# A change to a kernel

A Trainium2 kernel in Tile. Each change is traced through the code before it is run; then its result is given, and at the end why.

## The inputs

From the reference program:

~~~python
D_MODEL = 1024
BATCH = 1
SEQ = 256
DEPTH = 4
N_MIXERS = 3
MOBA_HEADS = 8
MOBA_HEAD_DIM = D_MODEL // MOBA_HEADS
MOBA_BLOCK = 256
MOBA_TOPK = 3
MOBA_Q_BLOCK = 64
SCONV_WIDTH = 3
GDN_HEADS = 8
GDN_HEAD_DIM = D_MODEL // GDN_HEADS
GDN_CONV_WIDTH = 4
GDN_CHUNK = 64
FFN_DIM = 2816
FFN_CONV_WIDTH = 3
NORM_EPS = 1e-6
NEG_INF = -1e30
N_MOBA = (DEPTH + 2) // 3
N_SCONV = (DEPTH + 1) // 3
N_GDN = DEPTH // 3
kernel_name = 'hybrid_moba_shortconv_gdn_convffn'
_drawn_inputs = setup_inputs
def setup_inputs(seed: int = 0) -> dict:
    key = jax.random.key(seed)
    ks = jax.random.split(key, 24)
    f32 = jnp.float32
    d = D_MODEL
    def dense(k, shape):
        return jax.random.normal(k, shape, f32) * (shape[-2] ** -0.5)
    def gain(k, shape):
        return 1.0 + 0.02 * jax.random.normal(k, shape, f32)
    def conv(k, shape):
        return jax.random.normal(k, shape, f32) * (shape[-2] ** -0.5)
    dt = jnp.exp(jax.random.uniform(ks[14], (N_GDN, GDN_HEADS), f32, math.log(1e-3), math.log(1e-1)))
    return {
        'x': jax.random.normal(ks[0], (BATCH, SEQ, d), f32),
        'mix_norm': gain(ks[1], (DEPTH, d)),
        'ffn_norm': gain(ks[2], (DEPTH, d)),
        'final_norm': gain(ks[3], (d,)),
        'moba_w_qkv': dense(ks[4], (N_MOBA, d, 3 * d)),
        'moba_w_o': dense(ks[5], (N_MOBA, d, d)),
        'sconv_w_in': dense(ks[6], (N_SCONV, d, 3 * d)),
        'sconv_conv': conv(ks[7], (N_SCONV, SCONV_WIDTH, d)),
        'sconv_w_out': dense(ks[8], (N_SCONV, d, d)),
        'gdn_w_in': dense(ks[9], (N_GDN, d, 4 * d + 2 * GDN_HEADS)),
        'gdn_conv': conv(ks[10], (N_GDN, GDN_CONV_WIDTH, 3 * d)),
        'gdn_a_log': jnp.log(jax.random.uniform(ks[11], (N_GDN, GDN_HEADS), f32, 1.0, 16.0)),
        'gdn_dt_bias': dt + jnp.log(-jnp.expm1(-dt)),
        'gdn_norm': gain(ks[12], (N_GDN, GDN_HEAD_DIM)),
        'gdn_w_o': dense(ks[13], (N_GDN, d, d)),
        'ffn_w_up': dense(ks[15], (DEPTH, d, 2 * FFN_DIM)),
        'ffn_conv': conv(ks[16], (DEPTH, FFN_CONV_WIDTH, 2 * FFN_DIM)),
        'ffn_w_down': dense(ks[17], (DEPTH, FFN_DIM, d)),
    }
def setup_inputs(seed=0):
    import zlib
    import numpy as np
    out = dict(_drawn_inputs(seed))
    spreads = {}
    factors = {}
    for name, (base, spread) in spreads.items():
        noise = np.random.default_rng([zlib.crc32(name.encode()), seed]).standard_normal(out[name].shape)
        drawn = base * np.exp(spread * noise) if base else spread * noise
        out[name] = jnp.asarray(drawn.astype(out[name].dtype))
    for name, factor in factors.items():
        out[name] = (out[name] * factor).astype(out[name].dtype)
    return out
~~~

## The kernel

This version passes the check below. Parts that the changes do not touch are left out, as marked.

~~~python
from contextlib import ExitStack
import numpy as np
import concourse.bass as bass
import concourse.tile as tile
from concourse import mybir
from concourse._compat import with_exitstack
F32 = mybir.dt.float32
F32R = mybir.dt.float32r
AF = mybir.ActivationFunctionType
ALU = mybir.AluOpType
PSUM = bass.MemoryType.PSUM
P = 128
D = 1024
T = 256
DEPTH = 4
KB = D // P
H = 8
FFN = 2816
FB = FFN // P
EPS = 1e-6
CH = 8
CW = CH * P
N_MOBA, N_SCONV, N_GDN = 2, 1, 1
G_H = 4
BLK = 32
NB = 5
NM = 6
GDN_FILL = "k0 k1 k2 k3 z0 z1 z2 z3 v0 v1 q0 q1 v2 v3 q2 q3"
WARM = 5
OUT = [slice(0, 1), slice(1, 3), slice(3, 5), slice(5, 7), slice(7, 8)]
TILE = 0.327
LAG = 1.75
L_HEAD, L_SOFTMAX, L_TURN, L_MIX, L_READY = 3.5, 9.0, 1.0, 2.5, 0.5
L_GATES, L_DECAYS, L_KEYS, L_QK, L_V, L_BLOCKS, L_JOIN, L_XI, L_OUT = 6.0, 3.0, 3.5, 7.0, 7.0, 10.0, 9.0, 2.0, 1.5
PV_MIX = 0
PV_FFN = PV_MIX + DEPTH * KB
PV_FIN = PV_FFN + DEPTH * KB
PV_SC = PV_FIN + KB
PV_GC = PV_SC + 3 * KB
PV_FC = PV_GC + 4 * 3 * KB
PV_GN = PV_FC + DEPTH * 3 * 2 * FB
PV_N = PV_GN + 1
C_ID = 0
C_ONE = C_ID + P
C_BASE = C_ONE + P
C_TRI = C_BASE + 3 * P
C_NEG = C_TRI + P
C_ST = C_NEG + P
C_N = C_ST + 2 * H
def constants():
    i = np.arange(P)
    c = np.zeros((P, C_N), np.float32)
    c[:, C_ID:C_ID + P] = np.eye(P)
    c[:, C_ONE:C_ONE + P] = 1.0
    dist0 = i[:, None] - i[None, :]
    dist1 = P + i[:, None] - np.arange(2 * P)[None, :]
    base = np.concatenate([dist0, dist1], 1).astype(np.float32)
    c[:, C_BASE:C_BASE + 3 * P] = np.where(base >= 0, base, 1e33)
    c[:, C_TRI:C_TRI + P] = i[:, None] <= i[None, :]
    c[:, C_NEG:C_NEG + P] = np.where(i[None, :] >= i[:, None], 0.0, -1e30)
    c[:, C_ST:C_ST + 2 * H] = i[:, None] % (2 * H) == np.arange(2 * H)[None, :]
    return c
def plan(n_k, *cuts):
    return [(g, ks) for groups, cut in cuts for ks in (range(cut), range(cut, n_k)) for g in groups if ks]
PAIRS = [(n, n + 1) for n in range(0, KB, 2)]
PLAN_ALL = plan(KB, (PAIRS, KB))
PLAN_HALVES = plan(KB, (PAIRS, KB // 2))
PLAN_DOWN = plan(FB, (PAIRS[:2], FB - 5), (PAIRS[2:3], FB), ([(KB - 2,), (KB - 1,)], FB))
QK_GROUPS = [(0, 1)] + [(h,) for h in range(2, H)]
class Stream:
    RAW, AHEAD, FINE = 4, 5, 4
    def __init__(self, nc, pool, dram, n):
        self.nc, self.pool, self.dram, self.n = nc, pool, dram, n
        self.raw, self.parts = {}, {}
        self.loaded = self.split = self.piece = 0
        self.at = 0
        self.later = []
    def pieces(self, c):
        n = 2 if c < self.FINE else 1
        return [slice(i * CW // n, (i + 1) * CW // n) for i in range(n)]
    def load_piece(self):
        c = self.loaded
        if c < self.n:
            if self.piece == 0:
                self.raw[c] = self.pool.tile([P, CW], F32, name="wraw", bufs=self.RAW)
            s = self.pieces(c)[self.piece]
            self.nc.sync.dma_start(out=self.raw[c][:, s], in_=self.dram[c][:, s])
            self.piece += 1
            if self.piece == len(self.pieces(c)):
                self.loaded, self.piece = c + 1, 0
                if c >= 8 and self.later:
                    out, src = self.later.pop(0)
                    self.nc.sync.dma_start(out=out, in_=src)
    def load(self):
        c = self.loaded
        while self.loaded == c and c < self.n:
            self.load_piece()
    def convert(self):
        c = self.split
        if c < self.n:
# ... lines 101 to 103 left out
            hi = self.pool.tile([P, CW], F32R, name="whi", bufs=self.AHEAD + 1)
            lo = self.pool.tile([P, CW], F32R, name="wlo", bufs=self.AHEAD + 1)
# ... lines 106 to 111 left out
    def take(self, n=1):
        c, o = divmod(self.at, CH)
        if o == 0:
            self.parts.pop(c - 1, None)
            while self.split < min(self.n, c + self.AHEAD):
                self.convert()
        self.at += n
        hi, lo = self.parts[c]
        s = slice(o * P, (o + n) * P)
        return hi[:, s], lo[:, s]
class Weave:
    def __init__(self):
        self.t, self.done, self.steps = 0.0, {}, []
    def set(self, name, lag=0.0):
        self.done[name] = self.t + lag
    def add(self, step):
        self.steps.append([self.t, step])
    def due(self, at):
        return max((self.done.get(n, 1e9) for n in at), default=self.t) if isinstance(at, tuple) else at
    def pump(self):
        while True:
            step = next((s for s in self.steps if self.due(s[0]) <= self.t), None)
            if step is None:
                return
            try:
                cost, wait = next(step[1])
                self.t += cost
                step[0] = wait if isinstance(wait, tuple) else self.t + wait
            except StopIteration:
                self.steps.remove(step)
    def until(self, at):
        while self.due(at) > self.t:
            self.t = min([self.due(at)] + [self.due(s[0]) for s in self.steps])
            assert self.t < 1e9, (at, [s[0] for s in self.steps])
            self.pump()
    def run(self, fill):
        for f in fill:
            if isinstance(f, tuple):
                self.until(f)
            else:
                self.t += f
            self.pump()
        while self.steps:
            self.until(min(self.due(s[0]) for s in self.steps))
            self.pump()
@with_exitstack
def trunk(ctx: ExitStack, tc: tile.TileContext, xT, wstream, pvec, cst, wba, hv, out):
    nc = tc.nc
    V, S, G = nc.vector, nc.scalar, nc.gpsimd
    keep = ctx.enter_context(tc.tile_pool(name="keep", bufs=1))
    wpool = ctx.enter_context(tc.tile_pool(name="wpool", bufs=1))
    psum = ctx.enter_context(tc.tile_pool(name="psum", bufs=1, space=PSUM))
    tmp = ctx.enter_context(tc.tile_pool(name="tmp", bufs=2))
    x = keep.tile([P, KB, T], F32, name="x")
    xht = keep.tile([P, KB, T], F32R, name="xh")
    xlt = keep.tile([P, KB, T], F32R, name="xl")
    xh, xl = [[z[:, k, :] for k in range(KB)] for z in (xht, xlt)]
    pv = keep.tile([P, PV_N], F32, name="pv")
    cs = keep.tile([P, C_N], F32, name="cs")
    xg = []
    half8 = keep.tile([P, 2, 2 * H], F32, name="half8")
    V.memset(half8[:, 0], -0.5)
    V.memset(half8[:, 1], 0.5)
    warm = keep.tile([P, 2 * H], F32, name="warm")
    S.activation(warm, half8[:, 0], AF.Square)
    ws = Stream(nc, wpool, wstream, wstream.shape[0])
    nc.sync.dma_start(out=pv[:, :PV_SC], in_=pvec[:, :PV_SC])
    for k in range(KB):
        nc.sync.dma_start(out=x[:, k], in_=xT[:, k])
        ws.load_piece()
    nc.sync.dma_start(out=cs[:, :C_TRI], in_=cst[:, :C_TRI])
    ws.later = [(pv[:, PV_SC:], pvec[:, PV_SC:]), (cs[:, C_TRI:], cst[:, C_TRI:])]
    class Tensor:
        last = None
        def matmul(self, *a, **k):
            self.last = nc.tensor.matmul(*a, **k)
        def transpose(self, *a, **k):
            self.last = nc.tensor.transpose(*a, **k)
    PE = Tensor()
    idle = keep.tile([P, T], F32, name="idle")
    V.memset(idle, 0.0)
    for _ in range(WARM):
        PE.matmul(psum.tile([P, 512], F32, name="sm", bufs=4)[:, :T], lhsT=idle[:, :P], rhs=idle,
                  start=True, stop=True)
    def after(inst):
        tc.add_manual_dep(inst.ins, PE.last.ins.name, mybir.DependencyInfo(
            mybir.DependencyClass.NoSync, mybir.DependencyReason.SCHED_ONLY), reason="a DMA's latency")
# ... lines 199 to 201 left out
    def bank(tag, bufs=4):
        return psum.tile([P, 512], F32, name=tag, bufs=bufs)
    def col(c):
        return pv[:, c:c + 1]
    sums = []
    def feed(n, gain, square=True):
        xn = x[:, n, :]
        if gain is not None:
            S.activation(xh[n], xn, AF.Copy, scale=col(gain + n))
            V.scalar_tensor_tensor(xl[n], xn, col(gain + n), xh[n].bitcast(F32),
                                   op0=ALU.mult, op1=ALU.subtract)
        if square:
            squares(n, KB - 1 if gain is None else KB)
        if gain is None:
            S.activation(xg[0][:, n, :], xn, AF.Copy, scale=col(PV_FIN + n))
    def squares(n, apart=KB):
        if n == 0:
            sums.clear()
        sq = tmp.tile([P, T], F32, name="sq", bufs=5)
        S.activation(sq, x[:, n, :], AF.Square)
        if 0 < n < apart:
            G.tensor_add(sums[0], sums[0], sq)
        else:
            sums.append(sq)
    wv = Weave()
    ctx.enter_context(tc.manual_schedule(engines={mybir.EngineType.PE}))
    class Norm:
        def steps(self, copy=True):
# ... lines 230 to 238 left out
            ms = tmp.tile([P, 2], F32, name="ms")
            V.tensor_scalar(ms, ps[:, 0:2], 1.0 / D, EPS, op0=ALU.mult, op1=ALU.add)
            self.rt = tmp.tile([P, 2], F32, name="rt")
# ... lines 242 to 248 left out
            if copy:
                self.rb = tmp.tile([P, T], F32, name="rb")
# ... lines 251 to 254 left out
    def product(ps, n, rh, rl):
        for k in range(n):
            wh, wl = ws.take()
            PE.matmul(ps, lhsT=wh, rhs=rh[k], start=(k == 0), stop=False, skip_group_check=True)
            PE.matmul(ps, lhsT=wh, rhs=rl[k], start=False, stop=False, skip_group_check=True)
            PE.matmul(ps, lhsT=wl, rhs=rh[k], start=False, stop=(k == n - 1), skip_group_check=True)
            yield TILE
    def products(pss, ks, n, rh, rl, width=2):
        for k in ks:
            for ps in pss:
                for g in range(width):
                    wh, wl = ws.take()
                    po = ps[:, g * T:(g + 1) * T]
                    first, last = k == 0 and g == 0, k == n - 1
                    PE.matmul(po, lhsT=wh, rhs=rh[k], start=first, stop=False, skip_group_check=True)
                    PE.matmul(po, lhsT=wh, rhs=rl[k], start=False, stop=False, skip_group_check=True)
                    PE.matmul(po, lhsT=wl, rhs=rh[k], start=False, stop=last, skip_group_check=True)
                yield width * TILE
    def pairs(z):
        return z.rearrange("p (g t) -> p g t", g=2)
    def residual(n_k, rh, rl, gain, order, needs=None):
        pss = {}
        for blocks, ks in order:
# ... lines 278 to 288 left out
    def split(dst_h, dst_l, src):
        S.copy(dst_h, src)
        V.tensor_sub(dst_l, src, dst_h.bitcast(F32))
    def conv(y, u, taps):
        S.activation(y, u, AF.Copy, scale=col(taps[0]))
        for d, c in enumerate(taps[1:], 1):
            V.scalar_tensor_tensor(y[:, d:], u[:, :T - d], col(c), y[:, d:], op0=ALU.mult, op1=ALU.add)
    def ffn(l, gain):
        base = PV_FC + l * 3 * 2 * FB
        nm = Norm()
        with tc.tile_pool(name=f"ffn{l}", bufs=1) as pool:
            ah = pool.tile([P, FB, T], F32R, name="ah")
            al = pool.tile([P, FB, T], F32R, name="al")
            def gate(j, ps):
                yield 0, ("norm",)
                u = pool.tile([P, 2, T], F32, name="u", bufs=2)
                V.tensor_mul(u, pairs(ps), nm.rb2)
                y = pool.tile([P, 2, T], F32, name="y", bufs=2)
                for g in range(2):
                    conv(y[:, g, :], u[:, g, :],
                         [base + k * 2 * FB + g * FB + j for k in (2, 1, 0)])
                S.activation(y[:, 0, :], y[:, 0, :], AF.Silu)
                a = pool.tile([P, T], F32, name="a", bufs=2)
                V.tensor_mul(a, y[:, 0, :], y[:, 1, :])
                split(ah[:, j, :], al[:, j, :], a)
            def fill():
                for j in range(FB):
                    ps = bank("mm")
                    yield from products([ps], range(KB), KB, xh, xl)
                    if j == 0:
                        wv.add(nm.steps())
                    wv.add(gate(j, ps))
                yield from residual(FB, [ah[:, j, :] for j in range(FB)], [al[:, j, :] for j in range(FB)],
                                    gain, PLAN_DOWN)
            wv.run(fill())
    def moba(gain):
        scale = P ** -0.5
        nm = Norm()
        with tc.tile_pool(name="moba", bufs=1) as pool:
            rq = pool.tile([P, 2, T], F32, name="rq")
            pT = pool.tile([P, H, 3, P], F32, name="pT")
            v = pool.tile([P, 2, D], F32, name="v")
            oh = pool.tile([P, H, T], F32R, name="oh")
            ol = pool.tile([P, H, T], F32R, name="ol")
            rows = (slice(0, P), slice(P, 3 * P))
            def head(h, ps):
# ... lines 335 to 338 left out
                qk = pool.tile([P, 2, T], F32, name="qk", bufs=2)
                V.tensor_mul(qk, pairs(ps), rq)
                nb = pool.tile([P, 3 * P], F32, name="nb", bufs=2)
# ... lines 342 to 346 left out
                p = pool.tile([P, 3 * P], F32, name="p", bufs=2)
                st = pool.tile([P, 6], F32, name="st", bufs=2)
# ... lines 349 to 401 left out
    def sconv(gain):
        nm = Norm()
        with tc.tile_pool(name="sconv", bufs=1) as pool:
            r2 = pool.tile([P, T], F32, name="r2")
            yh = pool.tile([P, KB, T], F32R, name="yh")
            yl = pool.tile([P, KB, T], F32R, name="yl")
            def gate(j, pcx, pb):
                yield 0, ("norm",)
                if j == 0:
                    V.tensor_mul(r2, nm.rb, nm.rb)
                c = pool.tile([P, T], F32, name="c", bufs=2)
                V.tensor_mul(c, pcx[:, :T], r2)
                V.tensor_mul(c, c, pcx[:, T:])
                y = pool.tile([P, T], F32, name="y", bufs=2)
                conv(y, c, [PV_SC + k * KB + j for k in (2, 1, 0)])
                V.tensor_mul(y, y, nm.rb)
                V.tensor_mul(y, y, pb[:, :T])
                split(yh[:, j, :], yl[:, j, :], y)
            def fill():
                for j in range(KB):
                    pcx, pb = bank("mm"), bank("mm")
                    yield from products([pcx], range(KB), KB, xh, xl)
                    if j == 0:
                        wv.add(nm.steps())
                    yield from product(pb[:, :T], KB, xh, xl)
                    wv.add(gate(j, pcx, pb))
                yield from residual(KB, [yh[:, j, :] for j in range(KB)], [yl[:, j, :] for j in range(KB)], gain,
                                    PLAN_ALL)
            wv.run(fill())
    def gdn(gain):
        nm = Norm()
        NS = 2 * H
        NQ = P // BLK
        with tc.tile_pool(name="gdn", bufs=1) as pool, \
                tc.tile_pool(name="gdn_dram", bufs=1, space=bass.MemoryType.DRAM) as dram:
            wb = pool.tile([P, KB, 2 * H], F32, name="wb")
            hp = pool.tile([P, 2 * H], F32, name="hp")
            nc.sync.dma_start(out=wb, in_=wba)
            nc.sync.dma_start(out=hp, in_=hv)
            ws2 = pool.tile([P, KB, 4 * H], F32R, name="ws2")
            S.copy(ws2[:, :, :2 * H], wb)
            V.tensor_sub(ws2[:, :, 2 * H:], wb, ws2[:, :, :2 * H].bitcast(F32))
            bt = pool.tile([P, 2, H], F32, name="bt")
            g = pool.tile([P, 2, H], F32, name="g")
            gc = pool.tile([P, 3, H], F32, name="gc")
            dl = pool.tile([P, H], F32, name="dl")
            eg = pool.tile([P, H], F32, name="eg")
            neg = pool.tile([P, H], F32, name="neg")
            ln = pool.tile([P, 2, NS], F32, name="ln")
            le = pool.tile([P, 2, NS], F32, name="le")
            rn = pool.tile([P, 2, NS], F32, name="rn")
            sk = pool.tile([P, NS], F32, name="sk")
            sw = pool.tile([P, H], F32, name="sw")
            qq, kk = [pool.tile([P, H, T], F32, name=n) for n in ("qq", "kk")]
            kt = pool.tile([P, H, P], F32, name="kt")
            def big(dt=F32):
                return pool.tile([P, NS, P], dt, name="big", bufs=NB)
            def block():
                return pool.tile([P, 1024], F32, name="block", bufs=1)
            dt, aq = big(), big()
            o = {}
            def taps(q, h):
                return [PV_GC + k * 3 * KB + q * KB + h for k in (3, 2, 1, 0)]
            def gates():
                e = pool.tile([P, 2, H], F32, name="e")
                ea = pool.tile([P, H], F32, name="ea")
# ... lines 468 to 472 left out
                gs = pool.tile([4 * H, T], F32, name="gs")
                S.copy(gs, pg[:4 * H, :T])
                yield 0, LAG
                pba = bank("sm")
                for t in range(2):
                    PE.matmul(pba[:, t * 16:(t + 1) * 16], lhsT=gs[:, t * P:(t + 1) * P],
                              rhs=cs[:4 * H, C_ST:C_ST + 2 * H], start=True, stop=True)
                with tc.high_priority():
                    for t in range(2):
                        V.tensor_scalar(bt[:, t, :], pba[:, t * 16:t * 16 + H], nm.rt[:, t:t + 1], None,
                                        op0=ALU.mult)
                        V.scalar_tensor_tensor(g[:, t, :], pba[:, t * 16 + H:t * 16 + 16], nm.rt[:, t:t + 1],
                                               hp[:, H:], op0=ALU.mult, op1=ALU.add)
                    S.activation(bt, bt, AF.Exp, scale=-1.0)
                    S.activation(e, g, AF.Abs)
                    S.activation(e, e, AF.Exp, scale=-1.0)
                    S.activation(ea, hp[:, :H], AF.Exp)
                    S.activation(e, e, AF.Ln, bias=1.0)
                    V.scalar_tensor_tensor(g, g, 0.0, e, op0=ALU.max, op1=ALU.add)
                    V.scalar_tensor_tensor(g, g, -1.0, ea.unsqueeze(1).to_broadcast([P, 2, H]),
                                           op0=ALU.mult, op1=ALU.mult)
                    V.tensor_scalar(bt, bt, 1.0, None, op0=ALU.add)
                    V.reciprocal(bt, bt)
                yield 0.1, L_GATES
                pg = bank("sm")
                PE.matmul(pg[:, 0:2 * H], lhsT=tri, rhs=g.rearrange("p a b -> p (a b)"), start=True, stop=False,
# ... lines 499 to 501 left out
                with tc.high_priority():
                    V.tensor_copy(gc.rearrange("p a b -> p (a b)"), pg[:, :3 * H])
                yield 0.1, LAG
                for m0 in range(0, NS, 4):
                    pd = bank("sm")
                    for i in range(4):
                        h, t = divmod(m0 + i, 2)
                        PE.matmul(pd[:, i * P:(i + 1) * P], lhsT=g[:, t, h:h + 1].to_broadcast([P, P]),
                                  rhs=tri, start=True, stop=True)
                    with tc.high_priority():
                        for i in range(4):
                            h, t = divmod(m0 + i, 2)
                            V.scalar_tensor_tensor(dt[:, m0 + i, :], pd[:, i * P:(i + 1) * P],
                                                   gc[:, t, h:h + 1], cs[:, C_NEG:C_NEG + P],
                                                   op0=ALU.subtract, op1=ALU.add)
                    yield 0.9, 0
                with tc.high_priority():
# ... lines 519 to 522 left out
                    S.activation(eg, gc[:, 1, :], AF.Exp)
                    V.tensor_scalar(neg, eg, -1.0, None, op0=ALU.mult)
                wv.set("decays", L_DECAYS)
            def mixed(q, n, ps, y):
                u = pool.tile([P, 2, T], F32, name="u", bufs=4)
                V.tensor_mul(u, pairs(ps), nm.rb2)
                for i in range(2):
                    conv(y[:, i, :], u[:, i, :], taps(q, n + i))
            def keys(n, ps):
# ... lines 532 to 534 left out
                S.activation(y, y, AF.Silu)
                yield 0, L_QK
                yield 0, ("decays",)
                pk = bank("sm")
                for i in range(4):
                    h, ts = n + i // 2, slice(i % 2 * P, (i % 2 + 1) * P)
                    PE.matmul(pk[:, i * P:(i + 1) * P], lhsT=kk[:, h, ts], rhs=kk[:, h, ts], start=True, stop=True)
                ms = slice(2 * n, 2 * n + 4)
                with tc.high_priority():
                    for i in range(4):
                        m = 2 * n + i
                        jk = pool.tile([P, P], F32, name="jk", bufs=1)
                        V.tensor_tensor_reduce(out=jk, in0=pk[:, i * P:(i + 1) * P], in1=ident, scale=1.0, scalar=0.0,
                                               op0=ALU.mult, op1=ALU.add, accum_out=ln[:, 1, m:m + 1])
                    V.tensor_scalar(le[:, 1, ms], ln[:, 1, ms], EPS, None, op0=ALU.add)
                    V.reciprocal(sk[:, ms], le[:, 1, ms])
                    s2 = sk[:, ms].rearrange("p (a t) -> p t a", t=2)
                    V.tensor_mul(s2, s2, bt[:, :, n:n + 2])
                    V.tensor_mul(sw[:, n:n + 2], s2[:, 0, :], dl[:, n:n + 2])
                    for i in range(4):
                        m = 2 * n + i
                        V.scalar_tensor_tensor(aq[:, m, :], pk[:, i * P:(i + 1) * P], sk[:, m:m + 1],
                                               dt[:, m, :], op0=ALU.mult, op1=ALU.mult)
                    for b in range(NQ):
                        bs = slice(b * BLK, (b + 1) * BLK)
                        with nc.allow_non_contiguous_dma(reason="32 values of a block's row"):
                            nc.sync.dma_start(out=o["d1"][b, ms].rearrange("m j c -> j m c"), in_=aq[bs, ms, bs])
                wv.set(f"k{n}", LAG)
                yield 0.9, L_KEYS
                pt = bank("sm")
                for i in range(2):
                    PE.transpose(pt[:, i * P:(i + 1) * P], kk[:, n + i, :P], ident)
                for i in range(2):
                    S.activation(kt[:, n + i, :], pt[:, i * P:(i + 1) * P], AF.Copy, scale=sw[:, n + i:n + i + 1])
                yield 0.22, 0
            def queries(n, ps):
                yield 0, ("norm",)
                y = qq[:, n:n + 2, :]
                mixed(0, n, ps, y)
                S.activation(y, y, AF.Silu)
                yield 0, L_QK
                if n == 0:
                    o["aq"] = big()
                pk, pt = bank("sm"), bank("sm")
                for i in range(4):
                    h, ts = n + i // 2, slice(i % 2 * P, (i % 2 + 1) * P)
                    PE.matmul(pk[:, i * P:(i + 1) * P], lhsT=kk[:, h, ts], rhs=qq[:, h, ts], start=True, stop=True)
                for i in range(4):
                    h, ts = n + i // 2, slice(i % 2 * P, (i % 2 + 1) * P)
                    PE.transpose(pt[:, i * P:(i + 1) * P], qq[:, h, ts], ident)
                for i in range(4):
                    m = 2 * n + i
                    V.scalar_tensor_tensor(o["aq"][:, m, :], pk[:, i * P:(i + 1) * P], sk[:, m:m + 1],
                                           dt[:, m, :], op0=ALU.mult, op1=ALU.mult)
                    jk = pool.tile([P, P], F32, name="jq", bufs=1)
                    S.activation(jk, pt[:, i * P:(i + 1) * P], AF.Square, accum_out=ln[:, 0, m:m + 1])
                if n == H - 2:
                    V.tensor_scalar(le[:, 0, :], ln[:, 0, :], EPS, float(P), op0=ALU.add, op1=ALU.mult)
                    G.tensor_tensor(rn[:, 0, :], le[:, 0, :], half8[:, 0, :], op=ALU.pow)
                wv.set(f"q{n}", LAG)
                yield 1.35, 0
            def values(n, ps):
                yield 0, ("norm",)
                y = pool.tile([P, 2, T], F32, name="u", bufs=4)
                mixed(2, n, ps, y)
                S.activation(y, y, AF.Silu)
                yield 0, L_V
                yield 0, ("lengths",)
                if n == 0:
                    o["r"] = big().rearrange("p (t a) i -> p t a i", t=2)
                pt = bank("sm")
                for i in range(4):
                    q, t = divmod(i, 2)
                    PE.transpose(pt[:, i * P:(i + 1) * P], y[:, q, t * P:(t + 1) * P], ident)
                for i in range(4):
                    q, t = divmod(i, 2)
                    m = 2 * (n + q) + t
                    S.activation(o["r"][:, t, n + q, :], pt[:, i * P:(i + 1) * P], AF.Copy, scale=rn[:, 1, m:m + 1])
                wv.set(f"v{n}", LAG)
                yield 0.44, 0
            zs, yhs, yls = {}, {}, {}
            def gate(n, ps):
                yield 0, ("norm",)
                z = zs[n] = pool.tile([P, 2, T], F32, name="z", bufs=4)
                V.tensor_mul(z, pairs(ps), nm.rb2)
                S.activation(z, z, AF.Silu)
                wv.set(f"z{n}")
            def invert():
                bl = block().rearrange("p (j c) -> p j c", j=BLK)
                xb = pool.tile([P, BLK // 2, BLK], F32, name="xb")
                xm = pool.tile([P, P + 8], F32, name="xm")
                xt = o["xt"] = big()
                G.memset(xb, 0.0)
                for s in range(2):
                    G.memset(xb[s * 64:(s + 1) * 64].rearrange("p j i -> p (j i)")[:, s::BLK + 2], 1.0)
                G.memset(xt, 0.0)
                yield 0, tuple(f"k{n}" for n in range(0, H, 2))
                G.tensor_tensor(rn[:, 1, :], le[:, 1, :], half8[:, 1, :], op=ALU.pow)
                wv.set("lengths", 2 * LAG)
                for s in range(2):
                    (G if s else nc.sync).dma_start(out=bl[s * 64:(s + 1) * 64], in_=o["d1"].rearrange("b m j c -> (b m) j c"))
                yield 0, L_BLOCKS
                busy = 0.0
                for k in range(BLK - 1):
                    n, r = k // 2 + 1, BLK - 1 - k
                    m = xm[:, :n * r].rearrange("p (n r) -> p n r", n=n)
                    first = V.tensor_mul(m, xb[:, :n, k:k + 1].to_broadcast([P, n, r]),
                                         bl[:, k:k + 1, k + 1:].to_broadcast([P, n, r]))
                    if busy == 0:
                        after(first)
                    V.tensor_sub(xb[:, :n, k + 1:], xb[:, :n, k + 1:], m)
                    busy += 2 * (0.16 + n * r / 960)
                    if busy > 1.2 or k == BLK - 2:
                        yield 0, 1.8 * busy
                        busy = 0.0
                d2 = dram.tile([2, NQ, NS, BLK // 2, BLK], F32, name="d2")
                nc.sync.dma_start(out=d2.rearrange("s b m i c -> (s b m) i c"), in_=xb)
                x2 = pool.tile([P, NS, BLK], F32, name="x2")
                with nc.allow_non_contiguous_dma(reason="32 values of a block's row"):
                    for b in (0, 2, 1, 3):
                        for s in range(2):
                            (G if s else nc.sync).dma_start(
                                out=xt[b * BLK + s:(b + 1) * BLK:2, :, b * BLK:(b + 1) * BLK],
                                in_=d2[s, b].rearrange("m i c -> i m c"))
                yield 0, L_JOIN
                xi = block()[:64].rearrange("p (m i) -> p m i", m=NS)
                with tc.high_priority():
                    after(G.memset(xi, 0.0))
                    for b in (0, 2, 1):
                        bs = slice(b * BLK, (b + 1) * BLK)
                        V.transpose(x2[bs] if b == 2 else xi[bs, :, bs], xt[bs, :, bs])
                yield 0, L_XI
                yield from join_half(BLK, (0, 64), (0,), lambda r, m: xi[r, m, r] if r.start == 0 else x2[r, m, :],
                                     lambda r, m: xt[r, m, r], xi, xt)
                yield from join_half(64, (0,), (), lambda r, m: xi[:, m, :], lambda r, m: xt[r, m, r], xi, xt)
                wv.set("inverse", LAG)
            def join_half(n, starts, lower, xi_of, xt_of, xi, xt):
                w = 512 // n
                groups = [range(m, min(m + w, NS)) for m in range(0, NS, w)]
                cols = lambda z, m: z[m // w][:, m % w * n:(m % w + 1) * n]
                wide = lambda z, r: z[r, :].rearrange("p (m i) -> p m i", i=n)
                pp = [bank("sm") for _ in groups]
                pm = [pool.tile([P, w, n], F32, name="m4", bufs=NM) for _ in groups]
                for b in starts:
                    up, dn = slice(b, b + n), slice(b + n, b + 2 * n)
                    for gi, gr in enumerate(groups):
                        for m in gr:
                            PE.matmul(cols(pp, m)[dn], lhsT=aq[up, m, dn], rhs=xi_of(up, m), start=True, stop=True)
                        with tc.high_priority():
                            if b + gi == 0:
                                S.mul(pm[gi][dn], wide(pp[gi], dn), -1.0)
                            else:
                                V.tensor_scalar(pm[gi][dn], wide(pp[gi], dn), -1.0, None, op0=ALU.mult)
                yield 1.4 * len(starts) * n / 32, LAG
                pzt = [bank("sm") for _ in groups]
                for b in starts:
                    up, dn = slice(b, b + n), slice(b + n, b + 2 * n)
                    for gi, gr in enumerate(groups):
                        ms = slice(gr[0], gr[-1] + 1)
                        for m in gr:
                            PE.matmul(cols(pzt, m)[up], lhsT=pm[gi][dn, m % w, :], rhs=xt_of(dn, m), start=True, stop=True)
                        with tc.high_priority():
                            (S.copy if b + gi else V.tensor_copy)(xt[up, ms, dn], wide(pzt[gi], up))
                    if b in lower:
                        pz = [bank("sm") for _ in groups]
                        for gi, gr in enumerate(groups):
                            ms = slice(gr[0], gr[-1] + 1)
                            for m in gr:
                                PE.matmul(cols(pz, m)[dn], lhsT=xt_of(dn, m), rhs=pm[gi][dn, m % w, :], start=True, stop=True)
                            with tc.high_priority():
                                S.copy(xi[dn, ms, up], wide(pz[gi], dn))
                yield 1.4 * (len(starts) + len(lower)) * n / 32, LAG
            def m4():
                return pool.tile([P, G_H, P], F32, name="m4", bufs=NM)
            def heads(s, one):
                ps = bank("sm")
                for a in range(G_H):
                    one(ps[:, a * P:(a + 1) * P], G_H * s + a)
                return ps
            def solve(s, t):
                pw = heads(s, lambda p, h: PE.matmul(p, lhsT=o["xt"][:, 2 * h + t, :], rhs=o["r"][:, t, h, :],
                                                     start=True, stop=True))
                w = m4()
                S.copy(w.rearrange("p a i -> p (a i)"), pw)
                return w
            def scores(s, t, w):
                return heads(s, lambda p, h: PE.matmul(p, lhsT=o["aq"][:, 2 * h + t, :], rhs=w[:, h % G_H, :],
                                                       start=True, stop=True))
            def finish(s, t, ot):
                if "og" not in o:
                    o["og"] = big().rearrange("p (a t) i -> p a t i", t=2)
                f = pool.tile([P, 2, G_H], F32, name="f", bufs=4)
                rq = rn[:, 0, 2 * G_H * s + t:2 * G_H * (s + 1):2]
                for a in range(G_H):
                    jk = pool.tile([P, P], F32, name="jq", bufs=1)
                    S.activation(jk, ot[:, a, :], AF.Square, scale=rq[:, a:a + 1], accum_out=f[:, 0, a:a + 1])
                V.tensor_scalar(f[:, 0, :], f[:, 0, :], 1.0 / P, EPS, op0=ALU.mult, op1=ALU.add)
                G.tensor_tensor(f[:, 1, :], f[:, 0, :], half8[:, 0, :G_H], op=ALU.pow)
                V.tensor_mul(f[:, 1, :], f[:, 1, :], rq)
                on = m4()
                V.tensor_mul(on, ot, f[:, 1, :].unsqueeze(2).to_broadcast([P, G_H, P]))
                yield 0, 3 * LAG
                pt = heads(s, lambda p, h: PE.transpose(p, on[:, h % G_H, :], ident))
                S.copy(o["og"][:, G_H * s:G_H * (s + 1), t, :], pt.rearrange("p (a i) -> p a i", a=G_H))
                wv.set(f"f{s}{t}")
                yield 0.44, 0
            def chunks(s):
                hs = slice(G_H * s, G_H * (s + 1))
                four = lambda p: p.rearrange("p (a i) -> p a i", a=G_H)
                yield 0, ("inverse", f"v{G_H * s}", f"v{G_H * s + 2}")
                w = solve(s, 0)
                yield 0.87, LAG
                pst = heads(s, lambda p, h: PE.matmul(p, lhsT=kt[:, h, :], rhs=w[:, h % G_H, :], start=True, stop=True))
                st = m4()
                S.copy(st.rearrange("p a i -> p (a i)"), pst)
                yield 0.87, (f"q{G_H * s}", f"q{G_H * s + 2}")
                wv.add(finish(s, 0, four(scores(s, 0, w))))
                yield 0.87, LAG / 2
                ps = heads(s, lambda p, h: PE.matmul(p, lhsT=kk[:, h, P:], rhs=st[:, h % G_H, :], start=True, stop=True))
                for a in range(G_H):
                    h = G_H * s + a
                    V.scalar_tensor_tensor(o["r"][:, 1, h, :], ps[:, a * P:(a + 1) * P], neg[:, h:h + 1],
                                           o["r"][:, 1, h, :], op0=ALU.mult, op1=ALU.add)
                pq = heads(s, lambda p, h: PE.matmul(p, lhsT=qq[:, h, P:], rhs=st[:, h % G_H, :], start=True, stop=True))
                qs = m4()
                V.tensor_mul(qs, four(pq), eg[:, hs].unsqueeze(2).to_broadcast([P, G_H, P]))
                yield 1.74, LAG
                w = solve(s, 1)
                yield 0.87, LAG
                po = scores(s, 1, w)
                V.tensor_add(qs, qs, four(po))
                yield 0.87, LAG
                yield from finish(s, 1, qs)
                for n in range(G_H * s, G_H * (s + 1), 2):
# ... lines 769 to 771 left out
                    yh, yl = [y[:, q, n % G_H:n % G_H + 2, :] for q in range(2)]
                    for i in range(2):
                        yhs[n + i], yls[n + i] = yh[:, i, :], yl[:, i, :]
                    z = zs.pop(n)
                    V.scalar_tensor_tensor(z, o["og"][:, n:n + 2].rearrange("p a t i -> p a (t i)"), col(PV_GN), z,
                                           op0=ALU.mult, op1=ALU.mult)
                    split(yh, yl, z)
                wv.set(f"o{s}", L_OUT)
            def fill():
                for n in list(wv.done):
                    if n != "norm":
                        wv.done.pop(n)
                o["d1"] = dram.tile([NQ, NS, BLK, BLK], F32, name="d1")
                for job in GDN_FILL.split():
                    ps = bank("mm")
                    yield from products([ps], range(KB), KB, xh, xl)
                    n = 2 * int(job[1:])
                    if job == "k0":
                        wv.add(nm.steps())
                        wv.add(gates())
                        wv.add(invert())
                        for s in range(2):
                            wv.add(chunks(s))
                    wv.add({"k": keys, "q": queries, "v": values, "z": gate}[job[0]](n, ps))
                yield from residual(KB, yhs, yls, gain, PLAN_HALVES, {0: ("o0",), KB // 2: ("o1",)})
            wv.run(fill())
# ... lines 798 to 800 left out
    for l in range(DEPTH):
        kind = l % 3
        subs.append((lambda g, l=l, kind=kind: moba(g) if kind == 0 else sconv(g) if kind == 1
                     else gdn(g), PV_FFN + l * KB))
        subs.append((lambda g, l=l: ffn(l, g), PV_MIX + (l + 1) * KB if l + 1 < DEPTH else None))
    for f, g in subs:
        if g is None:
            fin = ctx.enter_context(tc.tile_pool(name="fin", bufs=1))
            xg.append(fin.tile([P, KB, T], F32, name="xg"))
        f(g)
    nm = Norm()
    wv.add(nm.steps(copy=False))
    wv.run([])
    for i, n in enumerate(OUT):
        o = xg[0][:, n, :]
        V.tensor_mul(o, o, nm.rb.unsqueeze(1).to_broadcast([P, n.stop - n.start, T]))
        (nc.scalar if i % 2 else nc.sync).dma_start(out=out[:, n], in_=o)
def tiles(w, cols):
    k = w.shape[0] // P
    t = w.reshape(k, P, w.shape[1] // P, P).transpose(2, 0, 1, 3)
    return t[np.asarray(cols)].reshape(-1, P, P)
def turns(t, n, g):
    return t.reshape(-1, g, n, P, P).transpose(0, 2, 1, 3, 4)
def planned(w, order):
    t = tiles(w, range(KB)).reshape(KB, -1, P, P)
    return np.concatenate([t[list(g), ks.start:ks.stop].swapaxes(0, 1).reshape(-1, P, P) for g, ks in order])
def pack(t):
    return t.reshape(-1, CH, P, P).transpose(0, 2, 1, 3).reshape(-1, P, CW)
def layout(a):
    a = {k: np.asarray(v) for k, v in a.items()}
    parts = []
    n_of = [0, 0, 0]
    for l in range(DEPTH):
# ... lines 834 to 836 left out
        if kind == 0:
            w = a["moba_w_qkv"][j]
            qk = [turns(tiles(w, [c for h in hs for c in (h, H + h)]), KB, 2 * len(hs)) for hs in QK_GROUPS]
            parts.append(pack(np.concatenate([t.reshape(-1, P, P) for t in qk])))
            v = w[:, 2 * D:].reshape(KB, P, 2, 4, P).transpose(2, 0, 3, 1, 4).reshape(-1, P, P)
            parts.append(pack(v))
            parts.append(pack(planned(a["moba_w_o"][j], PLAN_HALVES)))
        elif kind == 1:
            w = a["sconv_w_in"][j]
            cx = turns(tiles(w, [c for i in range(KB) for c in (KB + i, 2 * KB + i)]), KB, 2)
            b = tiles(w, range(KB)).reshape(KB, KB, P, P)
            parts.append(pack(np.concatenate([cx.reshape(KB, 2 * KB, P, P), b], 1)))
            parts.append(pack(planned(a["sconv_w_out"][j], PLAN_ALL)))
        else:
            w = a["gdn_w_in"][j][:, :4 * D]
            cols = []
            for job in GDN_FILL.split():
                n = "qkvz".index(job[0]) * H + 2 * int(job[1:])
                cols += [n, n + 1]
# ... lines 856 to 859 left out
    cols = lambda z: z.reshape(-1, P).T
    pvec = np.concatenate([cols(a[k]) for k in ("mix_norm", "ffn_norm", "final_norm", "sconv_conv",
                                                "gdn_conv", "ffn_conv", "gdn_norm")], 1)
    return {
        "xT": np.ascontiguousarray(a["x"][0].T.reshape(KB, P, T).transpose(1, 0, 2)),
        "wstream": np.concatenate(parts, 0),
        "pvec": np.ascontiguousarray(pvec),
        "cst": constants(),
        "wba": np.ascontiguousarray(a["gdn_w_in"][0][:, 4 * D:].reshape(KB, P, 2 * H).transpose(1, 0, 2)),
        "hv": np.ascontiguousarray(np.broadcast_to(
            np.concatenate([a["gdn_a_log"][0], a["gdn_dt_bias"][0]])[None], (P, 2 * H))),
    }
def kernel(**inputs):
# ... lines 873 to 876 left out
    args = [nc.dram_tensor(n, v.shape, mybir.dt.from_np(v.dtype), kind="ExternalInput").ap()
            for n, v in arrays.items()]
    args.append(nc.dram_tensor("out", (P, KB, T), F32, kind="ExternalOutput").ap())
# ... lines 880 to 882 left out
    got = r.results[0]["out"]
    return np.ascontiguousarray(got.transpose(1, 0, 2).reshape(D, T).T)[None]
~~~

## The check

Each version is built for the chip and then run in the instruction-level simulator with its race detector on. The run must end, and the outputs must be finite and agree with the reference within bounds. A version can fail by a data race, a semaphore race, a deadlock, NaN or inf, wrong values, a read of memory that it has not written, or a refusal by the build. The simulator fills memory that was never written with NaN and refuses most reads of bytes that still belong to an earlier tile. Tile gives a tile its slot at its first write; tiles of one tag take their slots in the order in which the code first writes them, while other ready work may be reordered; a deadlock over slots is found when the kernel is built.

## Change 1, to the kernel above

~~~diff
--- before.py
+++ after.py
@@ -25,13 +25,13 @@
 BLK = 32
 NB = 5
 NM = 6
-GDN_FILL = "k0 k1 k2 k3 z0 z1 z2 z3 v0 v1 q0 q1 v2 v3 q2 q3"
+GDN_FILL = "k0 k1 k2 k3 z0 v0 z1 z2 v1 z3 q0 q1 v2 v3 q2 q3"
 WARM = 5
 OUT = [slice(0, 1), slice(1, 3), slice(3, 5), slice(5, 7), slice(7, 8)]
 TILE = 0.327
 LAG = 1.75
 L_HEAD, L_SOFTMAX, L_TURN, L_MIX, L_READY = 3.5, 9.0, 1.0, 2.5, 0.5
-L_GATES, L_DECAYS, L_KEYS, L_QK, L_V, L_BLOCKS, L_JOIN, L_XI, L_OUT = 6.0, 3.0, 3.5, 7.0, 7.0, 10.0, 9.0, 2.0, 1.5
+L_GATES, L_DECAYS, L_KEYS, L_QK, L_V, L_BLOCKS, L_JOIN, L_XI, L_OUT = 6.0, 3.0, 3.5, 6.5, 7.0, 7.0, 9.0, 2.0, 1.5
 PV_MIX = 0
 PV_FFN = PV_MIX + DEPTH * KB
 PV_FIN = PV_FFN + DEPTH * KB
@@ -46,7 +46,8 @@
 C_TRI = C_BASE + 3 * P
 C_NEG = C_TRI + P
 C_ST = C_NEG + P
-C_N = C_ST + 2 * H
+C_EO = C_ST + 2 * H
+C_N = C_EO + 2
 def constants():
     i = np.arange(P)
     c = np.zeros((P, C_N), np.float32)
@@ -59,6 +60,7 @@
     c[:, C_TRI:C_TRI + P] = i[:, None] <= i[None, :]
     c[:, C_NEG:C_NEG + P] = np.where(i[None, :] >= i[:, None], 0.0, -1e30)
     c[:, C_ST:C_ST + 2 * H] = i[:, None] % (2 * H) == np.arange(2 * H)[None, :]
+    c[:, C_EO:C_EO + 2] = i[:, None] % 2 == np.arange(2)[None, :]
     return c
 def plan(n_k, *cuts):
     return [(g, ks) for groups, cut in cuts for ks in (range(cut), range(cut, n_k)) for g in groups if ks]
@@ -558,7 +560,9 @@
                     for b in range(NQ):
                         bs = slice(b * BLK, (b + 1) * BLK)
                         with nc.allow_non_contiguous_dma(reason="32 values of a block's row"):
-                            nc.sync.dma_start(out=o["d1"][b, ms].rearrange("m j c -> j m c"), in_=aq[bs, ms, bs])
+                            nc.sync.dma_start(out=o["d1"][ms, b].rearrange("m j c -> j m c"), in_=aq[bs, ms, bs])
+                    G.dma_start(out=o["bl"][2 * NQ * ms.start:2 * NQ * ms.stop], in_=o["d1"][ms].rearrange(
+                        "m b j c -> (m b) (j c)").unsqueeze(1).to_broadcast([4 * NQ, 2, BLK * BLK]))
                 wv.set(f"k{n}", LAG)
                 yield 0.9, L_KEYS
                 pt = bank("sm")
@@ -620,19 +624,18 @@
                 S.activation(z, z, AF.Silu)
                 wv.set(f"z{n}")
             def invert():
-                bl = block().rearrange("p (j c) -> p j c", j=BLK)
+                bl = o["bl"].rearrange("p (j c) -> p j c", j=BLK)
                 xb = pool.tile([P, BLK // 2, BLK], F32, name="xb")
                 xm = pool.tile([P, P + 8], F32, name="xm")
                 xt = o["xt"] = big()
                 G.memset(xb, 0.0)
                 for s in range(2):
-                    G.memset(xb[s * 64:(s + 1) * 64].rearrange("p j i -> p (j i)")[:, s::BLK + 2], 1.0)
+                    G.tensor_copy(xb.rearrange("p j i -> p (j i)")[:, s::BLK + 2],
+                                  cs[:, C_EO + s:C_EO + s + 1].to_broadcast([P, BLK // 2]))
                 G.memset(xt, 0.0)
                 yield 0, tuple(f"k{n}" for n in range(0, H, 2))
                 G.tensor_tensor(rn[:, 1, :], le[:, 1, :], half8[:, 1, :], op=ALU.pow)
                 wv.set("lengths", 2 * LAG)
-                for s in range(2):
-                    (G if s else nc.sync).dma_start(out=bl[s * 64:(s + 1) * 64], in_=o["d1"].rearrange("b m j c -> (b m) j c"))
                 yield 0, L_BLOCKS
                 busy = 0.0
                 for k in range(BLK - 1):
@@ -645,17 +648,17 @@
                     V.tensor_sub(xb[:, :n, k + 1:], xb[:, :n, k + 1:], m)
                     busy += 2 * (0.16 + n * r / 960)
                     if busy > 1.2 or k == BLK - 2:
-                        yield 0, 1.8 * busy
+                        yield 0, 1.5 * busy
                         busy = 0.0
-                d2 = dram.tile([2, NQ, NS, BLK // 2, BLK], F32, name="d2")
-                nc.sync.dma_start(out=d2.rearrange("s b m i c -> (s b m) i c"), in_=xb)
+                d2 = dram.tile([NS, NQ, 2, BLK // 2, BLK], F32, name="d2")
+                nc.sync.dma_start(out=d2.rearrange("m b s i c -> (m b s) i c"), in_=xb)
                 x2 = pool.tile([P, NS, BLK], F32, name="x2")
                 with nc.allow_non_contiguous_dma(reason="32 values of a block's row"):
                     for b in (0, 2, 1, 3):
                         for s in range(2):
                             (G if s else nc.sync).dma_start(
                                 out=xt[b * BLK + s:(b + 1) * BLK:2, :, b * BLK:(b + 1) * BLK],
-                                in_=d2[s, b].rearrange("m i c -> i m c"))
+                                in_=d2[:, b, s].rearrange("m i c -> i m c"))
                 yield 0, L_JOIN
                 xi = block()[:64].rearrange("p (m i) -> p m i", m=NS)
                 with tc.high_priority():
@@ -781,7 +784,7 @@
                 for n in list(wv.done):
                     if n != "norm":
                         wv.done.pop(n)
-                o["d1"] = dram.tile([NQ, NS, BLK, BLK], F32, name="d1")
+                o["d1"], o["bl"] = dram.tile([NS, NQ, BLK, BLK], F32, name="d1"), block()
                 for job in GDN_FILL.split():
                     ps = bank("mm")
                     yield from products([ps], range(KB), KB, xh, xl)
~~~

### Trace

1. The hunks, in order.
- `GDN_FILL`: v0 and v1 move among the z jobs. Tags touched: mm, sm, u, z, big.
- `L_QK` 7.0 to 6.5, `L_BLOCKS` 10.0 to 7.0. Only the emission clock moves.
- `C_EO`, `C_N`: two parity columns are added to `cs`/`cst`.
- keys: `d1` is indexed [ms, b]; a Pool DMA broadcasts each head pair's blocks into `o["bl"]`.
- invert: `bl` is a view of `o["bl"]`; the diagonal seed comes from two Pool copies; the two late `bl` loads are removed.
- Loop spacing 1.8 to 1.5; `d2` becomes [NS, NQ, 2, 16, 32] and both its writer and readers are re-indexed.
- fill: `d1` is [NS, NQ, 32, 32]; `block()` is called here.

2. Job order against the packed weights. `layout` derives its columns from `GDN_FILL.split()`, and so does `fill`. Every job appears once: k0-3, z0-3, v0-3, q0-3. The stream follows the new order.

3. Constants. Is `C_EO` loaded before its use? `C_N` was 128+128+384+128+128+16 = 912 and is now 914. The deferred load is `(cs[:, C_TRI:], cst[:, C_TRI:])`, which reaches column 913, and it is issued after stream chunk 8, in the first layer. gdn is layer 2. `cst` comes from `constants()`, so its width follows. The added 8 bytes per partition are small. Closed by the open-ended slice.

4. The keys store. For n=0, `ms` is 0:4; `o["d1"][ms, b]` is [4,32,32], viewed as j m c, [32,4,32]. The source `aq[bs, ms, bs]` is [32,4,32]. For n=6, `ms` is 12:16. All 16 m and 4 b get written.

5. The broadcast load. Destination rows are 8*`ms.start` to 8*`ms.stop`: 0:32, 32:64, 64:96, 96:128. The source is d1[ms] as [16,1024], then [16,1,1024], then [16,2,1024]. Its element order is row (m*4+b)*2+s, so partition p = 8m+2b+s. The destination shape is [32,1024], the source [16,2,1024]: both 32768 elements in the same flat order. Would the build refuse the different rank? No printed line demonstrates a rank check, and the Trainium skill does not say. The destination steps partitions only in dim 0, and the repeat is on the source side, which the Trainium skill's DMA page permits. This stays a residual uncertainty.

6. Ordering of that load. The store goes through sync and the load through Pool, on the same DRAM tile. The DMA page says that queues do not order a DMA reading what another wrote; the completion semaphore does. `d1` is a Tile tile, so the read of d1[ms] after four writes gets that dependency. The V read of `bl` spans all 128 partitions and depends on all four loads. The removed loads took their waits with them, but the new ones carry their own.

7. The block tag, one slot. `o["bl"]` is called in fill and first written by the k0 load. `invert` makes only the view at its start, after `o["bl"]` exists. The second tile, `xi`, is first written by `G.memset(xi, 0.0)`, after the last elimination read. The first write of `xi` waits for `bl`'s release, and no reader of `bl` depends on `xi`. No cycle there.

8. The seed. Flat positions in 16x32: s=0 gives 0, 34, ..., 510; s=1 gives 1, 35, ..., 511; 16 each. Position 34n+s is row n, column 2n+s. Partition parity s selects 1.0, the other parity 0.0, which the memset already held. Source broadcast [P,16] matches. Pool reads and writes SBUF, and each core writes its own partitions in both memset and copy. Values fit p = 8m+2b+s.

9. Elimination trips. k=0: n=1, r=31, m is 31 wide. k=15: n=8, r=16, 128 wide. k=16: n=9, r=15, 135 wide, and `xm` holds 136. k=30: n=16, r=1. `xb` and `bl` share p, so each row meets its own block.

10. `d2`. Written as (m b s) i c, which is partition 8m+2b+s. Read as `d2[:, b, s]`, [16,16,32] turned to i m c. The destination takes partitions b*32+s step 2, 16 of them, matching i. No stale layout remains.

11. Emission order and the slots of big. `big` holds five: `dt`, `aq`, `xt`, `o["r"]`, `o["aq"]`. The sixth, `o["og"]`, can take the slot of the first `aq`, whose last readers are in join_half, before "inverse". Output y tiles may also use big (that line is left out). Could such a tile wait for `dt` while PE has residual products ahead of queries(6)? Since inversion now finishes earlier, the clock is estimated. Sum of n*r is 2856, so busy sums to 2*(4.96+2.975)=15.9; times 1.5 is 23.8, formerly 28.6. With k6 near 33, blocks 7, loop about 28 with rounding, join 9 and 2, and joins about 21, "inverse" falls near 103.

12. From there chunk 0 takes about 22 more, including finish's 3*LAG, then `L_OUT` 1.5: "o0" near 126. The sixteen jobs take 83.7 plus side costs of about 30, so q3's product ends near 115 and queries(6) runs near 122. Residual waits on ("o0",), so queries(6) should precede it on PE. The margin is a few microseconds and rests on partly omitted costs; no cycle follows from the printed lines.

13. The u tag, four slots. values holds its y until "lengths", set from the k6 stage, near 37. v0's product ends near 39, so the wait is only `L_V` = 7, against about 5.2 per job. At most two such y tiles are held with one transient u: within four. z has four tiles for four jobs. Is `rn[:, 1]` written before the scale in values reads it? The Pool pow is emitted before `wv.set("lengths", ...)`, and values yields on ("lengths",). `sk` for queries is likewise written in keys, and all k jobs precede q jobs.

14. Weighing. The permutation is consistent across `bl`, the seed, `xb` and `d2`. The riskiest new access is the Pool load of `o["bl"]`; its source is covered by the four stores `o["d1"][ms, b]`, and its flat order agrees. Remaining doubts are a rank check on that DMA and the emission margin of step 12. The forecast is that it passes.

Verdict before the run: it passes the check (chance of passing: 82 in 100).

### Result

The version read memory that it had not written, or went out of bounds.

~~~text
RuntimeError: Attempt to read data for sbuf tensor rn_7249 (id: 873) accessed memory that's potentially conflicting with
  - ah_4855 (line 302, id: 585)
~~~

## Trying a fix

The message says that a read of `rn` met bytes still belonging to `ah`, the earlier `ffn` tile from line 302. It does not name the reading line. `rn[:, 1]` is written before "lengths" is set, and `values` waits for that name. All of `rn[:, 0]` is written only by the `G.tensor_tensor` under `if n == H - 2` in `queries(6)`. `finish(0, 0)` reads `rn[:, 0, 0:8:2]`, yet `chunks(0)` waits only for "inverse", v0, v2, q0 and q2. The shorter `L_BLOCKS` and the factor 1.5 bring "inverse" forward, so that read is emitted before its write and gets no dependency on it. Both calls of `finish` lie behind the q wait in `chunks`; adding the name `f"q{H - 2}"` there orders both, independent of clock estimates, and keeps the faster inversion.

~~~diff
--- before.py
+++ after.py
@@ -751,5 +751,5 @@
                 st = m4()
                 S.copy(st.rearrange("p a i -> p (a i)"), pst)
-                yield 0.87, (f"q{G_H * s}", f"q{G_H * s + 2}")
+                yield 0.87, (f"q{G_H * s}", f"q{G_H * s + 2}", f"q{H - 2}")
                 wv.add(finish(s, 0, four(scores(s, 0, w))))
                 yield 0.87, LAG / 2
~~~

`queries(6)` emits the pow before it sets q6, so every `finish` now follows the write, and the last use of `dt` also precedes `og`. For s=1 the name repeats harmlessly. The two chunk streams may now run side by side: w and st of each, then two `on` tiles, fill the six `m4` slots, but w and st are free before more are needed. q6 waits for no chunk, so no cycle appears. The remaining doubt is the broadcast load or a slot deadlock from the changed emission order. Chance of passing: 87 in 100.

The patched version passed the check.

The pass confirms that naming q6 in the chunk's wait closes the unwritten read; the patched version was not run on a chip. The wait is wider than the data need: the first four heads use lengths whose squares q0 and q2 make, yet `scores(0, 0, w)`, the products with `st` and all later work of `chunks(0)` now stand behind q6. That overlap is given up. Writing `rn[:, 0]` per head pair in `queries` would keep it.

## Why change 1 failed

Tile orders a read only behind writes emitted earlier. The message names `rn` but no line; in the printed code the read in `finish` is the one that no named wait holds behind its write. `rn` already held its slot through the plane 1 write, which does not fill plane 0. The kernel before the change had the same gap, and only its later `"inverse"` protected it. A chip (not run) would be harmed too: no wait makes the read follow the later `pow`, so stale bytes would scale the output.

The trace in hindsight. Step 13 went wrong by omission. It asked "Is `rn[:, 1]` written before the scale in values reads it?" and closed `rn` on that plane alone; no step asked about `rn[:, 0]`. Setting `if n == H - 2:` beside the names that `chunks` awaits would have shown the gap.

Steps 11 and 12 held the warning: they put `"inverse"` near 103 and queries(6) near 122, yet compared queries(6) only with "o0", not with the first `finish`, about 3.5 after `"inverse"`. Those absolute times are rough: adding back the 3.0 of `L_BLOCKS` and the 4.8 of the loop would put the earlier kernel's `finish` before queries(6) as well, although that kernel passed. The missing name is firm evidence, the clock is not.

The recount of 2856, 23.8 and 28.6 holds. The doubt in step 5 about a rank check is answered for the build: the patched version keeps that DMA and passed.

To carry over. When a change can move the order in which woven steps are emitted, as shorter lags do, match every plane or slice a step reads with the step that writes it, and check that a wait, direct or through another step, or the code's own order puts the reader behind that write. A write made only on the last trip is not covered by waits on earlier trips.
